# A change to a kernel

A Trainium2 kernel in Tile for eight cores. Each change is traced through the code before it is run; then its result is given, and at the end why.

## The reference

~~~python
import jax, jax.numpy as jnp
from jax import lax
import numpy as np
D_MODEL = 1024
BATCH = 1
SEQ = 1024
DEPTH = 1
N_META = 16
HEAD_DIM = 64
MIX_WIDTH = D_MODEL
W_A = MIX_WIDTH // 2
W_B = MIX_WIDTH - W_A
N_HEADS_A = W_A // HEAD_DIM
N_HEADS_B = W_B // HEAD_DIM
CONV_A_WIDTH = 3
CONV_B_WIDTH = 31
IN_PROJ_WIDTH = 3 * W_A + 2 * W_B
D_FF = ((8 * D_MODEL // 3 + 255) // 256) * 256
RMS_EPS = 1e-6
LN_EPS = 1e-5
kernel_name = "hybrid_shortconv_conformer_block"
def rms_norm(x, g):
    xf = x.astype(jnp.float32)
    y = xf * lax.rsqrt(jnp.mean(xf * xf, axis=-1, keepdims=True) + RMS_EPS)
    return (y * g.astype(jnp.float32)).astype(x.dtype)
def layer_norm(x, g, b):
    xf = x.astype(jnp.float32)
    mu = jnp.mean(xf, axis=-1, keepdims=True)
    var = jnp.mean(jnp.square(xf - mu), axis=-1, keepdims=True)
    y = (xf - mu) * lax.rsqrt(var + LN_EPS)
    return (y * g.astype(jnp.float32) + b.astype(jnp.float32)).astype(x.dtype)
def causal_depthwise_conv(u, w):
    k = w.shape[0]
    return lax.conv_general_dilated(
        u, w[:, None, :].astype(u.dtype),
        window_strides=(1,), padding=[(k - 1, 0)],
        dimension_numbers=("NWC", "WIO", "NWC"),
        feature_group_count=u.shape[-1])
def mixer(xn, w_in, conv_a_w, conv_b_w, conv_b_bias, ln_b_gain, ln_b_bias, w_out):
    h = jnp.einsum("btd,de->bte", xn, w_in)
    b_gate, c_gate, h_a, glu_val, glu_gate = jnp.split(
        h, [W_A, 2 * W_A, 3 * W_A, 3 * W_A + W_B], axis=-1)
    y_a = b_gate * causal_depthwise_conv(c_gate * h_a, conv_a_w)
    g = glu_val * jax.nn.sigmoid(glu_gate)
    z = causal_depthwise_conv(g, conv_b_w) + conv_b_bias.astype(g.dtype)
    y_b = jax.nn.silu(layer_norm(z, ln_b_gain, ln_b_bias))
    y = jnp.concatenate([y_a, y_b], axis=-1)
    return jnp.einsum("bte,ed->btd", y, w_out)
def swiglu(xn, w_gate, w_up, w_down):
    a = jnp.einsum("btd,df->btf", xn, w_gate)
    u = jnp.einsum("btd,df->btf", xn, w_up)
    return jnp.einsum("btf,fd->btd", jax.nn.silu(a) * u, w_down)
def setup_float32(seed: int = 0) -> dict:
    key = jax.random.key(0)
    ks = jax.random.split(key, 20)
    f32 = jnp.float32
    def nrm(k, shape, scale):
        return jax.random.normal(k, shape, f32) * scale
    def gain(k, n):
        return jnp.ones((DEPTH, n), f32) + 0.05 * jax.random.normal(k, (DEPTH, n), f32)
    return {
        "x": jax.random.normal(ks[0], (BATCH, SEQ, D_MODEL), f32),
        "meta_tokens": nrm(ks[1], (N_META, D_MODEL), 1.0),
        "pre_mix_norm": gain(ks[2], D_MODEL),
        "w_in": nrm(ks[3], (DEPTH, D_MODEL, IN_PROJ_WIDTH), D_MODEL ** -0.5),
        "conv_a_w": nrm(ks[4], (DEPTH, CONV_A_WIDTH, W_A), CONV_A_WIDTH ** -0.5),
        "conv_b_w": nrm(ks[5], (DEPTH, CONV_B_WIDTH, W_B), CONV_B_WIDTH ** -0.5),
        "conv_b_bias": nrm(ks[6], (DEPTH, W_B), 0.02),
        "ln_b_gain": gain(ks[7], W_B),
        "ln_b_bias": nrm(ks[8], (DEPTH, W_B), 0.02),
        "w_out": nrm(ks[9], (DEPTH, MIX_WIDTH, D_MODEL), MIX_WIDTH ** -0.5),
        "post_mix_norm": gain(ks[10], D_MODEL),
        "pre_ffn_norm": gain(ks[11], D_MODEL),
        "w_gate": nrm(ks[12], (DEPTH, D_MODEL, D_FF), D_MODEL ** -0.5),
        "w_up": nrm(ks[13], (DEPTH, D_MODEL, D_FF), D_MODEL ** -0.5),
        "w_down": nrm(ks[14], (DEPTH, D_FF, D_MODEL), D_FF ** -0.5),
        "post_ffn_norm": gain(ks[15], D_MODEL),
    }
def reference_float32(x, meta_tokens, pre_mix_norm, w_in, conv_a_w, conv_b_w, conv_b_bias,
              ln_b_gain, ln_b_bias, w_out, post_mix_norm, pre_ffn_norm,
              w_gate, w_up, w_down, post_ffn_norm):
    b = x.shape[0]
    meta = jnp.broadcast_to(meta_tokens[None].astype(x.dtype), (b, N_META, x.shape[-1]))
    h = jnp.concatenate([meta, x], axis=1)
    for l in range(DEPTH):
        mix = mixer(rms_norm(h, pre_mix_norm[l]), w_in[l], conv_a_w[l], conv_b_w[l],
                    conv_b_bias[l], ln_b_gain[l], ln_b_bias[l], w_out[l])
        h = h + rms_norm(mix, post_mix_norm[l])
        ff = swiglu(rms_norm(h, pre_ffn_norm[l]), w_gate[l], w_up[l], w_down[l])
        h = h + rms_norm(ff, post_ffn_norm[l])
    return h[:, N_META:, :]
_drawn_inputs = setup_float32
def setup_float32(seed=0):
    import zlib
    import numpy as np
    out = dict(_drawn_inputs(seed))
    spreads = {}
    factors = {'conv_b_bias': 3.372, 'ln_b_bias': 6.503}
    for name, (base, spread) in spreads.items():
        noise = np.random.default_rng([zlib.crc32(name.encode()), seed]).standard_normal(out[name].shape)
        drawn = base * np.exp(spread * noise) if base else spread * noise
        out[name] = __import__('jax').numpy.asarray(drawn.astype(out[name].dtype))
    for name, factor in factors.items():
        out[name] = (out[name] * factor).astype(out[name].dtype)
    return out
def setup_inputs():
    return {k: jnp.asarray(v).astype(jnp.bfloat16) for k, v in setup_float32(0).items()}
def reference(**inputs):
    out = reference_float32(**{k: v.astype(jnp.float32) for k, v in inputs.items()})
    return jax.tree.map(lambda v: v.astype(jnp.bfloat16), out)
~~~

## The kernel

This version passes the check below.

~~~python
import ml_dtypes
import numpy as np
import concourse.bass as bass
from concourse import mybir
from concourse.libnrt import logical_to_physical_core_id
from concourse.replica_groups import get_dma_mask_from_physical
BF = mybir.dt.bfloat16
F32 = mybir.dt.float32
I32 = mybir.dt.int32
ACT = mybir.ActivationFunctionType
ALU = mybir.AluOpType
POOL = mybir.EngineType.Pool
SP = mybir.EngineType.SP
ACTE = mybir.EngineType.Activation
D = 1024
TOK = 128
HALO = 32
NT = TOK + HALO
DFF = 1408
KT = D // 128
FT = DFF // 128
RMS_EPS = 1e-6
LN_EPS = 1e-5
ARMS = 256
def input_shard_spec():
    return {
        "w_gate": (None, None, "hbm"),
        "w_up": (None, None, "hbm"),
        "w_down": (None, "hbm", None),
    }
def core_of(arm, rank):
    logical = arm.logical - arm.logical % 8 + rank
    me = int(arm) % 128
    phys = logical_to_physical_core_id(logical, arm.node_id_4)
    return phys % 8, get_dma_mask_from_physical(me, phys)
def constants():
    p = np.arange(128)[:, None]
    ident = (p == np.arange(128)[None]).astype(np.float32)
    ident2 = (p % 64 == np.arange(64)[None]).astype(np.float32)
    blk = (p // 64 == np.arange(128)[None] // 64) / 512.0
    sel = np.zeros((128, 2, 33), np.float32)
    for pi in range(2):
        for m in range(32):
            k = 30 - (m - pi)
            if 0 <= k <= 30:
                sel[k, pi, m] = 0.5
        sel[31, pi, 32] = 1.0
    hal = np.zeros((128, 32), np.float32)
    for t in range(32):
        hal[t, t] = 1.0
    for t in range(16):
        hal[32 + t, 16 + t] = 1.0
    return np.concatenate([ident, ident2, blk, sel.reshape(128, 66), hal], axis=1).astype(ml_dtypes.bfloat16)
def kernel(tc, ins, outs):
    nc = tc.nc
    V, S, G, T = nc.vector, nc.scalar, nc.gpsimd, nc.tensor
    with (
        tc.manual_schedule(),
        tc.sbuf_pool(name="const", bufs=1) as cp,
        tc.sbuf_pool(name="wts", bufs=1) as wp,
        tc.sbuf_pool(name="act", bufs=1) as ap,
        tc.sbuf_pool(name="work", bufs=3) as kp,
        tc.sbuf_pool(name="tiny", bufs=4) as tp,
        tc.psum_pool(name="psum", bufs=8) as pp,
    ):
        def psum(shape, dt=F32):
            return pp.tile(shape, dt, tag="ps", name="ps")
        const_t = nc.inline_tensor(constants(), name="const_bf")
        masks = np.ones((8, 48), np.float32)
        masks[0, :32] = 0.0
        masks[1:, 32:] = 0.0
        mask_t = nc.inline_tensor(masks, name="halo_masks")
        cst = cp.tile([128, 418], BF, name="cst")
        ident, ident2, blk = cst[:, 0:128], cst[:, 128:192], cst[:, 192:320]
        sel = cst[0:32, 320:386].rearrange("k (a m) -> k a m", a=2)
        hal = cst[0:48, 386:418]
        cmb = cp.tile([128, 256], F32, name="cmb")
        w_in = wp.tile([128, 5, KT, 512], BF, name="w_in", tag="early")
        w_in_src = ins["w_in"][0].rearrange("(k p) (s e) -> p s k e", p=128, s=5)
        w_out = wp.tile([128, KT, D], BF, name="w_out")
        w_out_src = ins["w_out"][0].rearrange("(k p) d -> p k d", p=128)
        w_g = wp.tile([128, KT, DFF], BF, name="w_g")
        w_u = wp.tile([128, KT, DFF], BF, name="w_u")
        gsrc = ins["w_gate"][0].rearrange("(k p) f -> p k f", p=128)
        usrc = ins["w_up"][0].rearrange("(k p) f -> p k f", p=128)
        xt = ap.tile([128, D], BF, name="xt")
        xhm = ap.tile([48, D], BF, name="xhm")
        msk = cp.tile([48, 1], F32, name="msk")
        x2 = ins["x"][0]
        for arm in tc.SwitchCoreId([SP], n=ARMS):
            r = arm.logical % 8
            nc.sync.dma_start(out=xt[:], in_=x2[r * TOK:(r + 1) * TOK, :])
        for arm in tc.SwitchCoreId([ACTE], n=ARMS):
            r = arm.logical % 8
            h = (r * TOK + (D - HALO)) % D
            S.dma_start(out=xhm[0:HALO, :], in_=x2[h:h + HALO, :])
            S.dma_start(out=msk[:], in_=mask_t[r:r + 1, :].rearrange("o p -> p o"))
        S.dma_start(out=cst[:], in_=const_t[:, :])
        S.dma_start(out=xhm[HALO:48, :], in_=ins["meta_tokens"][:, :])
        hg = [ap.tile([128, 512], BF, name=f"hg{o}") for o in range(2)]
        wbn = cp.tile([32, 512], BF, name="wbn")
        prm = cp.tile([5, 512], BF, name="prm")
        gns = cp.tile([8, 128], BF, name="gns")
        G.dma_start(out=gns[:], in_=ins["pre_mix_norm"][0].rearrange("(k p) -> k p", p=128))
        gpm, gpr = [cp.tile([128, 512], BF, name=nm) for nm in ("gpm", "gpr")]
        for t, nm in ((gpm, "post_mix_norm"), (gpr, "pre_ffn_norm")):
            V.memset(t[:], 0.0)
            for h in range(2):
                G.dma_start(out=t[h * 64:(h + 1) * 64:32, :],
                            in_=ins[nm][0:1, h * 512:(h + 1) * 512].broadcast_to([2, 512]))
        G.dma_start(out=wbn[0:31, :], in_=ins["conv_b_w"][0])
        G.dma_start(out=wbn[31:32, :], in_=ins["conv_b_bias"][0:1, :])
        G.dma_start(out=prm[0:3, :], in_=ins["conv_a_w"][0])
        G.dma_start(out=prm[3:4, :], in_=ins["ln_b_gain"][0:1, :])
        G.dma_start(out=prm[4:5, :], in_=ins["ln_b_bias"][0:1, :])
        for lo, hi in ((0, 2), (2, 4), (4, 8)):
            nc.sync.dma_start(out=w_in[:, 4, lo:hi], in_=w_in_src[:, 4, lo:hi])
        for s in (3, 1, 2, 0):
            for c in (slice(0, 256), slice(256, 512)):
                nc.sync.dma_start(out=w_in[:, s, :, c], in_=w_in_src[:, s, :, c])
        def halves(name, src, parts=2):
            t = cp.tile([128, D // parts], BF, name=name)
            for h in range(parts):
                n = 128 // parts
                nc.sync.dma_start(
                    out=t[h * n:(h + 1) * n, :],
                    in_=src[0:1, h * (D // parts):(h + 1) * (D // parts)].broadcast_to([n, D // parts]))
            return t
        for lo, hi in ((0, 4), (4, 6), (6, 8)):
            nc.sync.dma_start(out=w_out[:, lo:hi], in_=w_out_src[:, lo:hi])
        def ffn_loads(*cols):
            for lo, hi in cols:
                for w, src in ((w_g, gsrc), (w_u, usrc)):
                    for k in range(0, KT, 2):
                        nc.sync.dma_start(out=w[:, k:k + 2, lo:hi], in_=src[:, k:k + 2, lo:hi])
        ffn_loads((0, 256), (256, 512))
        ones = cp.tile([128, 128], BF, name="ones")
        V.memset(ones[:], 1.0)
        eps = cp.tile([128, 2], F32, name="eps")
        V.memset(eps[:, 0:1], RMS_EPS)
        V.memset(eps[:, 1:2], LN_EPS)
        mhalf = cp.tile([128, 1], F32, name="mhalf")
        V.memset(mhalf[:], -0.5)
        ss0 = cp.tile([128, 4], F32, name="ss0")
        V.memset(ss0[:], 1.0)
        junk_a = cp.tile([128, 8], F32, name="junk_a")
        tables = []
        def act_table(fn):
            tables.append(fn)
            S.activation(junk_a[:, len(tables) - 1:len(tables)], eps[:, 0:1], fn)
        act_table(ACT.Sqrt)
        def keep_warm(n):
            warm = psum([128, 128])
            for _ in range(n):
                T.matmul(warm[:], ones[:], ones[:], start=True, stop=True)
        keep_warm(32)
        xn = ap.tile([128, D], BF, name="xn")
        junk1 = kp.tile([128, D], BF, tag="junk", name="junk", bufs=1)
        S.activation(junk1[:, 0:512], xt[:, 0:512], ACT.Square, accum_out=ss0[:, 0:1])
        V.scalar_tensor_tensor(out=xn[:, 0:512], in0=xt[:, 512:1024], scalar=1.0, in1=xt[:, 512:1024],
                               op0=ALU.mult, op1=ALU.mult, accum_out=ss0[:, 1:2])
        V.tensor_scalar(out=ss0[:, 2:3], in0=ss0[:, 1:2], scalar1=1.0 / D, scalar2=RMS_EPS,
                        op0=ALU.mult, op1=ALU.add)
        rt0 = cp.tile([128, 2], F32, name="rt0")
        rs0 = cp.tile([128, 2], F32, name="rs0")
        gcol_ps = psum([128, 8])
        T.matmul(gcol_ps[:], gns[:], ident[0:8, 0:8], start=True, stop=True)
        keep_warm(8)
        gcol = cp.tile([128, 8], F32, name="gcol")
        S.activation(rt0[:, 0:1], ss0[:, 0:1], ACT.Sqrt, scale=1.0 / D, bias=ss0[:, 2:3])
        V.reciprocal(rs0[:, 0:1], rt0[:, 0:1])
        xhn = ap.tile([48, D], BF, name="xhn")
        for h in range(2):
            cs_ = slice(h * 512, (h + 1) * 512)
            V.tensor_scalar(out=xn[:, cs_], in0=xt[:, cs_], scalar1=rs0[:, 0:1], scalar2=None, op0=ALU.mult)
        V.tensor_copy(out=gcol[:], in_=gcol_ps[:])
        junk1 = kp.tile([128, D], BF, tag="junk", name="junk", bufs=1)
        S.activation(junk1[0:48, :], xhm[:], ACT.Square, accum_out=ss0[0:48, 3:4])
        S.activation(rt0[0:48, 1:2], ss0[0:48, 3:4], ACT.Sqrt, scale=1.0 / D, bias=eps[0:48, 0:1])
        xT = ap.tile([128, KT, NT], BF, name="xT")
        tp0, tp1, tph = psum([128, 4, 128]), psum([128, 4, 128]), psum([128, KT, HALO])
        for k in range(KT):
            T.matmul((tp1 if k % 2 else tp0)[:, k // 2, :], xn[:, k * 128:(k + 1) * 128], ident,
                     start=True, stop=True)
        V.tensor_tensor(out=xT[:, 0:4:2, HALO:], in0=tp0[:, 0:2],
                        in1=gcol[:, 0:4:2].unsqueeze(2).broadcast_to([128, 2, 128]), op=ALU.mult)
        for k in (1, 3, 5, 7):
            S.activation(xT[:, k, HALO:], tp1[:, k // 2, :], ACT.Copy, scale=gcol[:, k:k + 1])
        V.tensor_tensor(out=xT[:, 4:8:2, HALO:], in0=tp0[:, 2:4],
                        in1=gcol[:, 4:8:2].unsqueeze(2).broadcast_to([128, 2, 128]), op=ALU.mult)
        V.reciprocal(rs0[0:48, 1:2], rt0[0:48, 1:2])
        V.tensor_scalar(out=xhn[:], in0=xhm[:], scalar1=rs0[0:48, 1:2], scalar2=msk[:],
                        op0=ALU.mult, op1=ALU.mult)
        for t in (gpm, gpr):
            V.stream_shuffle(t[:].bitcast(F32), t[:].bitcast(F32), [0] * 32)
        tap = psum([128, 8, 33])
        def halo_T():
            for k in range(KT):
                T.matmul(tph[:, k, :], xhn[:, k * 128:(k + 1) * 128], hal, start=True, stop=True)
            V.tensor_tensor(out=xT[:, :, 0:HALO], in0=tph[:], in1=gcol[:].unsqueeze(2).broadcast_to([128, KT, HALO]),
                            op=ALU.mult)
        toe = wp.tile([128, 8, 16, 2, 64], BF, name="toe", tag="toe")
        def build_toe(g, eng):
            eng.tensor_tensor(
                out=toe[:, g].rearrange("p j o (c d) -> p (j o) c d", d=2),
                in0=wt2[:, g].unsqueeze(2).broadcast_to([128, 32, 32, 2]),
                in1=ident2.rearrange("p (c d) -> p c d", d=2).unsqueeze(1).broadcast_to([128, 32, 32, 2]),
                op=ALU.mult,
            )
        def in_proj(sec, g, off):
            ps = psum([128, NT])
            for k in range(KT):
                T.matmul(ps[:, off:], w_in[:, sec, k, g * 128:(g + 1) * 128], xT[:, k, off:],
                         start=(k == 0), stop=(k == KT - 1))
            return ps
        gg = ap.tile([128, 8, NT // 2], BF, name="gg")
        gates = [psum([128, NT]) for _ in range(4)]
        def gate(k, c):
            for g in range(4):
                T.matmul(gates[g][:, c], w_in[:, 4, k, g * 128:(g + 1) * 128], xT[:, k, c],
                         start=(k == 0), stop=(k == KT - 1))
        wt2 = cp.tile([128, 8, 32, 2], BF, name="wt2")
        zbias = cp.tile([128, 8], F32, name="zbias")
        def taps():
            for pi in range(2):
                for g in range(8):
                    T.matmul(tap[pi * 64:(pi + 1) * 64, g, :], wbn[:, g * 64:(g + 1) * 64], sel[:, pi, :],
                             start=True, stop=True)
            S.copy(out=wt2[:], in_=tap[:, :, 0:32].unsqueeze(3).broadcast_to([128, 8, 32, 2]))
            S.copy(out=zbias[:].unsqueeze(2), in_=tap[:, :, 32:33])
            act_table(ACT.Tanh)
        for k in range(KT):
            gate(k, slice(HALO, NT))
            if k == 2:
                taps()
            if k == 5:
                halo_T()
        for k in range(KT):
            gate(k, slice(0, HALO))
        build_toe(6, G)
        build_toe(7, G)
        for h in range(2):
            G.tensor_copy(out=cmb[:, h * 64:(h + 1) * 64], in_=ident2)
        for a in range(4):
            r = slice(a * 32, (a + 1) * 32)
            G.tensor_copy(out=cmb[r, 128:256].rearrange("p (b c) -> p b c", b=4),
                          in_=ident[r, r].unsqueeze(1).broadcast_to([32, 4, 32]))
        xr = [ap.tile([128, 512], BF, name=f"xr{o}") for o in range(2)]
        xg = [ap.tile([128, 512], F32, name=f"xg{o}") for o in range(2)]
        gmr = ap.tile([128, 512], F32, name="gmr")
        for o in range(2):
            for h in range(2):
                G.tensor_copy(out=xr[o][h * 64:(h + 1) * 64, :],
                              in_=xt[o * 64:(o + 1) * 64, h * 512:(h + 1) * 512])
        G.tensor_mul(gmr[:], gpm[:], gpr[:])
        G.tensor_mul(xg[0][:], xr[0][:], gpr[:])
        th = []
        for g in range(4):
            t = ap.tile([128, NT], BF, name=f"th{g}")
            S.activation(t[:], gates[g][:], ACT.Tanh, scale=0.5)
            th.append(t)
        act_table(ACT.Sqrt)
        def glu_b(g):
            ps = in_proj(3, g, 0)
            for hh in range(2):
                rows = slice(hh * 64, (hh + 1) * 64)
                for p in range(2):
                    V.scalar_tensor_tensor(
                        out=gg[p * 64:(p + 1) * 64, 2 * g + hh, :],
                        in0=th[g][rows, p::2], scalar=1.0, in1=ps[rows, p::2],
                        op0=ALU.add, op1=ALU.mult)
        build_toe(0, V)
        build_toe(1, V)
        build_toe(2, V)
        glu_b(0)
        glu_b(1)
        build_toe(3, V)
        glu_b(2)
        glu_b(3)
        build_toe(4, V)
        cs = []
        A0 = HALO - 2
        for g in range(4):
            pc = in_proj(1, g, A0)
            t = ap.tile([128, NT], BF, name=f"cs{g}")
            S.copy(out=t[:, A0:], in_=pc[:, A0:])
            cs.append(t)
        pps = psum([128, 4, 5])
        for g in range(4):
            T.matmul(pps[:, g, :], prm[:, g * 128:(g + 1) * 128], ident[0:5, 0:5], start=True, stop=True)
        pcol = cp.tile([128, 4, 5], F32, name="pcol")
        S.copy(out=pcol[:], in_=pps[:])
        z = ap.tile([128, 8, 64], BF, name="z")
        zq = ap.tile([128, 8, 64], BF, name="zq")
        NB = HALO // 2
        def conv(q):
            for g in ((0, 1, 2, 3) if q == 0 else (6, 7, 4, 5)):
                pz = psum([128, 64])
                for j in range(16):
                    T.matmul(pz[:], toe[:, g, j].rearrange("p o c -> p (o c)"),
                             gg[:, g, NB - j:NB - j + 64], start=(j == 0), stop=(j == 15))
                S.activation(z[:, g, :], pz[:], ACT.Identity, bias=zbias[:, g:g + 1])
        conv(0)
        build_toe(5, V)
        S.activation(zq[:, 0:4], z[:, 0:4], ACT.Square)
        ya = [ap.tile([128, TOK], F32, name=f"ca{g}") for g in range(4)]
        for gp in (0, 2):
            us = []
            for g in (gp, gp + 1):
                ph = in_proj(2, g, A0)
                u = kp.tile([128, NT], BF, tag="u", name="u")
                V.tensor_mul(u[:, A0:], cs[g][:, A0:], ph[:, A0:])
                us.append(u)
            for g, u in zip((gp, gp + 1), us):
                S.activation(ya[g][:], u[:, A0:NT - 2], ACT.Copy, scale=pcol[:, g, 0:1])
            for j in (1, 2):
                for g, u in zip((gp, gp + 1), us):
                    V.scalar_tensor_tensor(out=ya[g][:], in0=u[:, A0 + j:NT - 2 + j], scalar=pcol[:, g, j:j + 1],
                                           in1=ya[g][:], op0=ALU.mult, op1=ALU.add)
        conv(1)
        S.activation(zq[:, 4:8], z[:, 4:8], ACT.Square)
        pst = psum([128, 2, 64])
        def stats(lo, hi):
            for g in range(lo, hi):
                T.matmul(pst[:, 0, :], blk, z[:, g, :], start=(g == 0), stop=(g == 7))
        def stats2(lo, hi):
            for g in range(lo, hi):
                T.matmul(pst2[:], blk, zq[:, g, :], start=(g == 0), stop=(g == 7))
        pst2 = psum([128, 64])
        yT = ap.tile([128, 8, TOK], BF, name="yT")
        pbs = []
        def b_proj(g):
            pb = psum([128, TOK])
            for k in range(KT):
                T.matmul(pb[:], w_in[:, 0, k, g * 128:(g + 1) * 128], xT[:, k, HALO:],
                         start=(k == 0), stop=(k == KT - 1))
            bs = kp.tile([128, TOK], BF, tag="bs", name="bs", bufs=4)
            return pb, bs
        def b_evac(g, pb, bs, eng):
            if eng is S:
                S.copy(out=bs[:], in_=pb[:])
            else:
                V.tensor_copy(out=bs[:], in_=pb[:])
            G.tensor_mul(yT[:, g, :], ya[g][:], bs[:])
        mu = pst[:, 0, :]
        m2 = ap.tile([128, 64], F32, name="m2")
        zc = ap.tile([128, 8, 64], F32, name="zc")
        var = ap.tile([128, 64], F32, name="var")
        sd = ap.tile([128, 64], F32, name="sd")
        rs = ap.tile([128, 64], F32, name="rs")
        zn = ap.tile([128, 8, 64], BF, name="zn")
        stats(0, 4)
        stats2(0, 4)
        b_evac(0, *b_proj(0), S)
        stats(4, 8)
        stats2(4, 8)
        S.activation(m2[:], mu, ACT.Square)
        V.tensor_sub(var[:], pst2[:], m2[:])
        V.tensor_scalar(out=var[:], in0=var[:], scalar1=0.0, scalar2=None, op0=ALU.max)
        V.tensor_sub(zc[:], z[:], mu.unsqueeze(1).broadcast_to([128, 8, 64]))
        b_evac(1, *b_proj(1), S)
        S.activation(sd[:], var[:], ACT.Sqrt, bias=eps[:, 1:2])
        act_table(ACT.Silu)
        V.reciprocal(rs[:], sd[:])
        b_evac(2, *b_proj(2), V)
        pb3 = b_proj(3)
        for gp in range(2):
            g4 = slice(gp * 4, (gp + 1) * 4)
            V.tensor_mul(zn[:, g4, :], zc[:, g4, :], rs[:].unsqueeze(1).broadcast_to([128, 4, 64]))
            if gp == 0:
                b_evac(3, *pb3, V)
        def shuffle(gp):
            zs = psum([128, 2, 2, 64])
            for p in range(2):
                for hh in range(2):
                    T.matmul(zs[hh * 64:(hh + 1) * 64, :, p, :], ident[:, p * 64:(p + 1) * 64],
                             zn[:, gp * 4 + hh:(gp + 1) * 4:2, :], start=True, stop=True)
            for j in range(2):
                g = gp * 2 + j
                S.activation(yT[:, 4 + g, :].rearrange("c (t p) -> c t p", p=2),
                             zs[:, j].rearrange("c p t -> c t p"), ACT.Silu,
                             scale=pcol[:, g, 3:4], bias=pcol[:, g, 4:5])
        late = wp.tile([128, 5 * KT * 512], BF, name="late", tag="early")
        w_d = late[:, 0:FT * D].rearrange("p (i d) -> p i d", i=FT)
        aT = late[:, FT * D:FT * (D + 256)].rearrange("p (i t) -> p i t", i=FT)
        rest = late[:, FT * (D + 256):FT * (D + 256) + 6144]
        hres = [rest[:, o * 1024:(o + 1) * 1024].bitcast(F32) for o in range(2)]
        mixr = [rest[:, 2048 + o * 1024:3072 + o * 1024].bitcast(F32) for o in range(2)]
        mixg = [rest[:, 4096 + o * 512:4608 + o * 512] for o in range(2)]
        mixs = [rest[:, 5120 + o * 512:5632 + o * 512] for o in range(2)]
        dsrc = ins["w_down"][0].rearrange("(k p) d -> p k d", p=128)
        HTo = ap.tile([128, 2, 4, 2, 64], BF, name="HTo")
        HTp = ap.tile([128, 2, 4, 2, 64], BF, name="HTp")
        rp0 = ap.tile([128, 512], BF, name="rp0")
        rpq = [ap.tile([128, 256], BF, name=f"rpq{o}") for o in range(2)]
        got = wp.tile([128, 4, 8, 256], BF, name="got", tag="toe")
        got0 = got[:, 0:2].rearrange("p a r c -> p (a r c)").rearrange("p (r c) -> p r c", r=8)
        gotq = [got[:, 2], got[:, 3]]
        r2c = ap.tile([128, 2], F32, name="r2c")
        r2p = ap.tile([128, 2], F32, name="r2p")
        shared = [HTp, r2p, rp0, *rpq, got]
        with tc.collective(replica_groups=[list(range(8))], shared_outs=[t[:] for t in shared], sems=10) as cc:
            own, reads = cc.sems[9], []
            def to_pair(dst, src, sem):
                reads.append(src)
                for arm in tc.SwitchCoreId([POOL], n=ARMS):
                    pnc, mask = core_of(arm, (arm.logical % 8) ^ 1)
                    cc.remote_dma(dst, src, remote_sem=sem, pid=pnc, routing_id=arm.pa.rid, dma_engine_mask=mask,
                                  local_sem=own)
                cc.wait_inc(sem, 16, acquire=[dst])
            def out_proj(ps, o, ks):
                for k in ks:
                    for h in range(2):
                        T.matmul(ps[h * 64:(h + 1) * 64, :], yT[:, k, o * 64:(o + 1) * 64],
                                 w_out[:, k, h * 512:(h + 1) * 512], start=(k == 0), stop=(k == KT - 1))
            def tiny(nm):
                return tp.tile([128, 1], F32, tag=nm, name=nm, bufs=4)
            def sumsq(src, n=512):
                junk = kp.tile([128, D], BF, tag="junk", name="junk", bufs=1)
                ss = tiny("ss")
                S.activation(junk[:, :n], src, ACT.Square, accum_out=ss[:])
                return ss
            def combine(ss, four=False):
                pt = psum([128, 1])
                T.matmul(pt[:], cmb[:, 128:256] if four else cmb[:, 0:128], ss[:], start=True, stop=True)
                return pt
            def inv_root(pt):
                rt = tiny("rt")
                S.activation(rt[:], pt[:], ACT.Sqrt, scale=1.0 / D, bias=eps[:, 0:1])
                r = tiny("r")
                V.reciprocal(r[:], rt[:])
                return r
            mix = [psum([128, 512]) for o in range(2)]
            V.memset(mixr[0][0:1, 0:1], 0.0)
            def mean_sq(ss, ms=None):
                pt = combine(ss)
                ms = tiny("ms") if ms is None else ms
                V.tensor_scalar(out=ms[:], in0=pt[:], scalar1=1.0 / D, scalar2=RMS_EPS, op0=ALU.mult, op1=ALU.add)
                return ms
            halfc = [slice(0, 256), slice(256, 512)]
            r1 = [tiny("r1") for _ in range(2)]
            def post_norm(o, ss):
                V.tensor_mul(mixr[o][:, halfc[0]], mix[o][:, halfc[0]], gmr[:, halfc[0]])
                ms = mean_sq(ss)
                V.tensor_mul(mixr[o][:, halfc[1]], mix[o][:, halfc[1]], gmr[:, halfc[1]])
                G.tensor_tensor(out=r1[o][:], in0=ms[:], in1=mhalf[:], op=ALU.pow)
                if o == 0:
                    G.tensor_mul(xg[1][:], xr[1][:], gpr[:])
                for c in halfc:
                    V.scalar_tensor_tensor(out=hg[o][:, c], in0=mixr[o][:, c], scalar=r1[o][:], in1=xg[o][:, c],
                                           op0=ALU.mult, op1=ALU.add)
            def transposed(o, hc):
                ps = psum([128, 2, 2, 64])
                for kk in range(2):
                    c = (hc * 2 + kk) * 128
                    T.matmul(ps[:, kk].rearrange("p h t -> p (h t)"), hg[o][:, c:c + 128], ident,
                             start=True, stop=True)
                S.copy(out=HTo[:, o, hc * 2:hc * 2 + 2], in_=ps[:])
            def send_half(o):
                to_pair(HTp[:, o], HTo[:, o], cc.sems[o])
            out_proj(mix[0], 0, [0])
            out_proj(mix[1], 1, [0])
            shuffle(0)
            out_proj(mix[0], 0, [1, 2])
            shuffle(1)
            out_proj(mix[0], 0, [3, 4])
            out_proj(mix[1], 1, [1])
            out_proj(mix[0], 0, [5, 6, 7])
            ss = sumsq(mix[0][:])
            out_proj(mix[1], 1, [2, 3, 4])
            post_norm(0, ss)
            out_proj(mix[1], 1, [5, 6, 7])
            ss = sumsq(mix[1][:])
            transposed(0, 0)
            post_norm(1, ss)
            transposed(0, 1)
            send_half(0)
            def gate_up(i, ps, H, o=None, js=(0, 1)):
                cols = slice(i * 128, (i + 1) * 128)
                base = 128 * (H is HTp)
                for j in js:
                    w = (w_g, w_u)[j]
                    for k in (0, 1, 4, 5, 2, 3, 6, 7):
                        if o is None:
                            rhs, dst = H[:, :, k % 4, k // 4, :], ps[:, j, base:base + 128]
                        else:
                            rhs, dst = H[:, o, k % 4, k // 4, :], ps[:, j, base + o * 64:base + (o + 1) * 64]
                        T.matmul(dst, w[:, k, cols], rhs, start=(k == 0), stop=(k == 7))
            r2b = ap.tile([128, 256], F32, name="r2b")
            aus = {}
            def glu_a(i, ps):
                t = kp.tile([128, 2, 256], F32, tag="au", name="au", bufs=3)
                V.tensor_mul(t[:], ps[:], r2b[:].unsqueeze(1).broadcast_to([128, 2, 256]))
                sg = kp.tile([128, 256], BF, tag="sg", name="sg")
                S.activation(sg[:], t[:, 0, :], ACT.Silu)
                aus[i] = (sg, t)
            def glu_b2(i):
                sg, t = aus.pop(i)
                V.tensor_mul(aT[:, i, :], sg[:], t[:, 1, :])
            def glu(i, ps):
                glu_a(i, ps)
                if i:
                    glu_b2(i - 1)
            def row_of(col):
                w = kp.tile([128, 128], F32, tag="bc", name="bc", bufs=2)
                V.tensor_scalar(out=w[:], in0=ones[:], scalar1=col, scalar2=0.5, op0=ALU.mult, op1=ALU.mult)
                return w
            def spread(w, dst):
                T.matmul(dst, w[:], cmb[:, 0:64], start=True, stop=True)
            EARLY = 4
            early = [psum([128, 2, 256]) for _ in range(EARLY)]
            gate_up(0, early[0], HTo, 0)
            gate_up(1, early[1], HTo, 0)
            for o in range(2):
                S.copy(out=mixs[o], in_=mix[o][:])
            gate_up(2, early[2], HTo, 0, [0])
            gate_up(3, early[3], HTo, 0, [0])
            transposed(1, 0)
            transposed(1, 1)
            send_half(1)
            G.memset(w_g[0:1, 0, 512:513], 0.0)
            ffn_loads((512, 768), (768, 1024), (1024, 1408))
            ssb = [None, None]
            for o in range(2):
                V.tensor_mul(mixg[o], mixs[o], gpm[:])
                V.scalar_tensor_tensor(out=hres[o], in0=mixg[o], scalar=r1[o][:], in1=xr[o][:],
                                       op0=ALU.mult, op1=ALU.add)
                ssb[o] = sumsq(hres[o])
            gate_up(0, early[0], HTo, 1)
            gate_up(1, early[1], HTo, 1)
            for o in (0, 1):
                gate_up(2, early[2], HTo, o, [1])
                gate_up(3, early[3], HTo, o, [1])
            for i in (2, 3):
                gate_up(i, early[i], HTo, 1, [0])
            ms2 = cp.tile([128, 2], F32, name="ms2")
            for o in range(2):
                mean_sq(ssb[o], ms2[:, o:o + 1])
            G.tensor_tensor(out=r2c[:], in0=ms2[:], in1=mhalf[:].broadcast_to([128, 2]), op=ALU.pow)
            gate_up(0, early[0], HTp, 0)
            gate_up(1, early[1], HTp, 0)
            to_pair(r2p[:], r2c[:], cc.sems[8])
            G.memset(w_d[0:1, 0, 0:1], 0.0)
            nc.sync.dma_start(out=w_d[:, 0:6], in_=dsrc[:, 0:6])
            nc.sync.dma_start(out=w_d[:, 6:11], in_=dsrc[:, 6:11])
            gpf = halves("gpf", ins["post_ffn_norm"])
            gpq = halves("gpq", ins["post_ffn_norm"], 4)
            gate_up(0, early[0], HTp, 1)
            gate_up(1, early[1], HTp, 1)
            gate_up(2, early[2], HTp)
            gate_up(3, early[3], HTp)
            rows_ps = psum([128, 256])
            spread(row_of(r2c[:, 0:1]), rows_ps[:, 0:64])
            spread(row_of(r2c[:, 1:2]), rows_ps[:, 64:128])
            spread(row_of(r2p[:, 0:1]), rows_ps[:, 128:192])
            spread(row_of(r2p[:, 1:2]), rows_ps[:, 192:256])
            S.copy(out=r2b[:], in_=rows_ps[:])
            for i in range(EARLY):
                glu(i, early[i])
            for i in range(EARLY, FT):
                ps = psum([128, 2, 256])
                gate_up(i, ps, HTo)
                gate_up(i, ps, HTp)
                glu(i, ps)
            glu_b2(FT - 1)
            act_table(ACT.Sqrt)
            hq = [ap.tile([128, 256], F32, name=f"hq{o}") for o in range(2)]
            for o in range(2):
                for q in range(4):
                    src = (q // 2) * 64 + o * 32
                    G.tensor_copy(out=hq[o][q * 32:(q + 1) * 32, :],
                                  in_=hres[1][src:src + 32, (q % 2) * 256:(q % 2 + 1) * 256])
            def down(t0, parts, extra=None, midway=None):
                n, w = 128 // parts, D // parts
                ps = psum([128, w])
                for i in range(FT):
                    for q in range(parts):
                        T.matmul(ps[q * n:(q + 1) * n, :], aT[:, i, t0:t0 + n], w_d[:, i, q * w:(q + 1) * w],
                                 start=(i == 0), stop=(i == FT - 1 and extra is None), tile_position=(0, q * n))
                    if i == 6 and midway is not None:
                        midway()
                if extra is not None:
                    for q in range(parts):
                        T.matmul(ps[q * n:(q + 1) * n, :], ident[:, q * n:(q + 1) * n], extra[:],
                                 start=False, stop=True, tile_position=(0, q * n))
                return ps
            def partial(ps, t0, dst, sem):
                part = ap.tile([128, ps.shape[-1]], BF, name=f"part{t0}")
                V.tensor_copy(out=part[:], in_=ps[:])
                to_pair(dst[:], part[:], sem)
                return part
            pid2 = nc.partition_id(engines=[mybir.EngineType.SP, mybir.EngineType.Activation])
            def norm_a(ps, g):
                w = g.shape[-1]
                ss = sumsq(ps[:], w)
                fg = kp.tile([128, 512], F32, tag="fg", name="fg", bufs=2)
                V.tensor_mul(fg[:, :w], ps[:], g[:])
                return ss, fg
            def norm_b(pt, fg, res, got, sem):
                w = res.shape[-1]
                r = inv_root(pt)
                fin = ap.tile([128, w], BF, name=f"fin{sem}")
                V.scalar_tensor_tensor(out=fin[:], in0=fg[:, :w], scalar=r[:], in1=res[:],
                                       op0=ALU.mult, op1=ALU.add)
                for arm in tc.SwitchCoreId([POOL], n=ARMS):
                    rank = arm.logical % 8
                    pnc, mask = core_of(arm, 0)
                    if rank == 0:
                        G.tensor_copy(out=got[:, 0, :], in_=fin[:])
                        cc.wait_inc(cc.sems[sem], 3 * 16 + 4 * 8, acquire=[got])
                    else:
                        cc.remote_dma(got[:, rank, :], fin[:], remote_sem=cc.sems[sem], pid=pnc,
                                      routing_id=arm.pa.rid, dma_engine_mask=mask, local_sem=own)
                return fin
            pts = {}
            partial(down(128, 2), 0, rp0, cc.sems[2])
            p0 = down(0, 2, rp0)
            ss, fg0 = norm_a(p0, gpf)
            def mid0():
                pts[0] = combine(ss)
            p = down(192, 4, None, mid0)
            fin0 = norm_b(pts[0], fg0, hres[0], got0, 5)
            part1 = partial(p, 64, rpq[0], cc.sems[3])
            part2 = partial(down(224, 4), 96, rpq[1], cc.sems[4])
            p1 = down(64, 4, rpq[0])
            ss, fg1 = norm_a(p1, gpq)
            def mid1():
                pts[1] = combine(ss, True)
            p2 = down(96, 4, rpq[1], mid1)
            fin1 = norm_b(pts[1], fg1, hq[0], gotq[0], 6)
            ss, fg2 = norm_a(p2, gpq)
            fin2 = norm_b(combine(ss, True), fg2, hq[1], gotq[1], 7)
            for arm in tc.SwitchCoreId([POOL], n=ARMS):
                n = 0 if arm.logical % 8 == 0 else bin(core_of(arm, 0)[1]).count("1")
                cc.wait_inc(own, len(reads) * 16 + 3 * n, block_collective=True,
                            acquire_for_writing=[*reads, *([f[:] for f in (fin0, fin1, fin2)] if n else [])])
        rows = outs[0][0].rearrange("(r t) d -> t r d", t=TOK)
        with tc.If(pid2 == 0):
            for h, eng in enumerate((nc.sync, S)):
                eng.dma_start(out=rows[0:64, :, h * 512:(h + 1) * 512], in_=got0[h * 64:(h + 1) * 64])
        for o in range(2):
            r0 = 64 + o * 32
            with tc.If(pid2 == 0):
                for q in range(4):
                    (S if q % 2 else nc.sync).dma_start(out=rows[r0:r0 + 32, :, q * 256:(q + 1) * 256],
                                                        in_=gotq[o][q * 32:(q + 1) * 32])
~~~

## The check

Each version is built for the chip and then run in the instruction-level simulator with its race detector on. The run must end, and the outputs must be finite and agree with the reference within bounds. A version can fail by a data race, a semaphore race, a deadlock, NaN or inf, wrong values, a read of memory that it has not written, or a refusal by the build. The simulator fills memory that was never written with NaN and refuses most reads of bytes that still belong to an earlier tile. Tile gives a tile its slot at its first write; tiles of one tag take their slots in the order in which the code first writes them, while other ready work may be reordered; a deadlock over slots is found when the kernel is built.

## Change 1, to the kernel above

~~~diff
--- before.py
+++ after.py
@@ -87,32 +87,43 @@
         xhm = ap.tile([48, D], BF, name="xhm")
         msk = cp.tile([48, 1], F32, name="msk")
         x2 = ins["x"][0]
+        ones = cp.tile([128, 128], BF, name="ones")
+        V.memset(ones[:], 1.0)
         for arm in tc.SwitchCoreId([SP], n=ARMS):
             r = arm.logical % 8
+            h = (r * TOK + (D - HALO)) % D
             nc.sync.dma_start(out=xt[:], in_=x2[r * TOK:(r + 1) * TOK, :])
+            nc.sync.dma_start(out=xhm[0:HALO, :], in_=x2[h:h + HALO, :])
+        eps = cp.tile([128, 2], F32, name="eps")
+        V.memset(eps[:, 0:1], RMS_EPS)
+        V.memset(eps[:, 1:2], LN_EPS)
+        junk_a = cp.tile([128, 8], F32, name="junk_a")
+        tables = []
+        def act_table(fn):
+            tables.append(fn)
+            S.activation(junk_a[:, len(tables) - 1:len(tables)], eps[:, 0:1], fn)
+        act_table(ACT.Sqrt)
+        S.dma_start(out=cst[:], in_=const_t[:, :])
         for arm in tc.SwitchCoreId([ACTE], n=ARMS):
             r = arm.logical % 8
-            h = (r * TOK + (D - HALO)) % D
-            S.dma_start(out=xhm[0:HALO, :], in_=x2[h:h + HALO, :])
             S.dma_start(out=msk[:], in_=mask_t[r:r + 1, :].rearrange("o p -> p o"))
-        S.dma_start(out=cst[:], in_=const_t[:, :])
-        S.dma_start(out=xhm[HALO:48, :], in_=ins["meta_tokens"][:, :])
         hg = [ap.tile([128, 512], BF, name=f"hg{o}") for o in range(2)]
         wbn = cp.tile([32, 512], BF, name="wbn")
         prm = cp.tile([5, 512], BF, name="prm")
         gns = cp.tile([8, 128], BF, name="gns")
+        G.dma_start(out=xhm[HALO:48, :], in_=ins["meta_tokens"][:, :])
         G.dma_start(out=gns[:], in_=ins["pre_mix_norm"][0].rearrange("(k p) -> k p", p=128))
+        G.dma_start(out=wbn[0:31, :], in_=ins["conv_b_w"][0])
+        G.dma_start(out=wbn[31:32, :], in_=ins["conv_b_bias"][0:1, :])
+        G.dma_start(out=prm[0:3, :], in_=ins["conv_a_w"][0])
+        G.dma_start(out=prm[3:4, :], in_=ins["ln_b_gain"][0:1, :])
+        G.dma_start(out=prm[4:5, :], in_=ins["ln_b_bias"][0:1, :])
         gpm, gpr = [cp.tile([128, 512], BF, name=nm) for nm in ("gpm", "gpr")]
         for t, nm in ((gpm, "post_mix_norm"), (gpr, "pre_ffn_norm")):
             V.memset(t[:], 0.0)
             for h in range(2):
                 G.dma_start(out=t[h * 64:(h + 1) * 64:32, :],
                             in_=ins[nm][0:1, h * 512:(h + 1) * 512].broadcast_to([2, 512]))
-        G.dma_start(out=wbn[0:31, :], in_=ins["conv_b_w"][0])
-        G.dma_start(out=wbn[31:32, :], in_=ins["conv_b_bias"][0:1, :])
-        G.dma_start(out=prm[0:3, :], in_=ins["conv_a_w"][0])
-        G.dma_start(out=prm[3:4, :], in_=ins["ln_b_gain"][0:1, :])
-        G.dma_start(out=prm[4:5, :], in_=ins["ln_b_bias"][0:1, :])
         for lo, hi in ((0, 2), (2, 4), (4, 8)):
             nc.sync.dma_start(out=w_in[:, 4, lo:hi], in_=w_in_src[:, 4, lo:hi])
         for s in (3, 1, 2, 0):
@@ -134,21 +145,10 @@
                     for k in range(0, KT, 2):
                         nc.sync.dma_start(out=w[:, k:k + 2, lo:hi], in_=src[:, k:k + 2, lo:hi])
         ffn_loads((0, 256), (256, 512))
-        ones = cp.tile([128, 128], BF, name="ones")
-        V.memset(ones[:], 1.0)
-        eps = cp.tile([128, 2], F32, name="eps")
-        V.memset(eps[:, 0:1], RMS_EPS)
-        V.memset(eps[:, 1:2], LN_EPS)
         mhalf = cp.tile([128, 1], F32, name="mhalf")
         V.memset(mhalf[:], -0.5)
         ss0 = cp.tile([128, 4], F32, name="ss0")
         V.memset(ss0[:], 1.0)
-        junk_a = cp.tile([128, 8], F32, name="junk_a")
-        tables = []
-        def act_table(fn):
-            tables.append(fn)
-            S.activation(junk_a[:, len(tables) - 1:len(tables)], eps[:, 0:1], fn)
-        act_table(ACT.Sqrt)
         def keep_warm(n):
             warm = psum([128, 128])
             for _ in range(n):
@@ -191,8 +191,6 @@
         V.reciprocal(rs0[0:48, 1:2], rt0[0:48, 1:2])
         V.tensor_scalar(out=xhn[:], in0=xhm[:], scalar1=rs0[0:48, 1:2], scalar2=msk[:],
                         op0=ALU.mult, op1=ALU.mult)
-        for t in (gpm, gpr):
-            V.stream_shuffle(t[:].bitcast(F32), t[:].bitcast(F32), [0] * 32)
         tap = psum([128, 8, 33])
         def halo_T():
             for k in range(KT):
@@ -252,8 +250,6 @@
             for h in range(2):
                 G.tensor_copy(out=xr[o][h * 64:(h + 1) * 64, :],
                               in_=xt[o * 64:(o + 1) * 64, h * 512:(h + 1) * 512])
-        G.tensor_mul(gmr[:], gpm[:], gpr[:])
-        G.tensor_mul(xg[0][:], xr[0][:], gpr[:])
         th = []
         for g in range(4):
             t = ap.tile([128, NT], BF, name=f"th{g}")
@@ -301,6 +297,10 @@
                              gg[:, g, NB - j:NB - j + 64], start=(j == 0), stop=(j == 15))
                 S.activation(z[:, g, :], pz[:], ACT.Identity, bias=zbias[:, g:g + 1])
         conv(0)
+        for t in (gpm, gpr):
+            V.stream_shuffle(t[:].bitcast(F32), t[:].bitcast(F32), [0] * 32)
+        G.tensor_mul(gmr[:], gpm[:], gpr[:])
+        G.tensor_mul(xg[0][:], xr[0][:], gpr[:])
         build_toe(5, V)
         S.activation(zq[:, 0:4], z[:, 0:4], ACT.Square)
         ya = [ap.tile([128, TOK], F32, name=f"ca{g}") for g in range(4)]
~~~

### Trace

1. The hunks, in order.
 - Setup: `ones`, `eps`, `junk_a`, `tables`, `act_table` and the first `act_table(ACT.Sqrt)` move above most loads. The load of `xhm[0:HALO]` moves from the ACT queue to the SP queue, inside the SP switch. `cst` is issued before the ACT switch. `xhm[HALO:48]` goes from ACT to Pool. The `wbn` and `prm` loads go ahead of the `gpm`/`gpr` loads on Pool.
 - The old definitions of `ones`, `eps`, `junk_a`, `act_table` are removed.
 - The two `stream_shuffle` calls leave the place before `tap`.
 - `gmr` and `xg[0]` multiplies leave the Pool block after `xr`.
 - Both come back after `conv(0)`, before `build_toe(5, V)`.

2. Names. Is anything used before it is bound? `h` in the SP arm is computed there from `r`; `x2`, `xhm` and `xt` are bound above. `act_table` uses `eps`, `junk_a` and `tables`, all bound just above the call. `keep_warm` reads `ones`, now earlier. `cp` and `ap` are open. `mhalf` and `ss0` stay before their readers. Closed.

3. Halo load. For r=0, h = (0+992)%1024 = 992, rows 992:1024; r=1 gives 1120%1024 = 96, rows 96:128; r=7 gives 1888%1024 = 864, rows 864:896. These are the old values. SP rows 0:32 and Pool rows 32:48 of `xhm` are disjoint. The reader `S.activation(junk1[0:48, :], xhm[:], ACT.Square, ...)` now depends on an SP DMA and a Pool DMA. Tile tracks RAW dependences from the tile access history and makes the semaphores. Can a DMA inside a switch arm be waited for outside it? `xt` already is written by SP in that switch and read by `S.activation(junk1[:, 0:512], xt[:, 0:512], ...)`, and every arm issues the same two loads, so counts agree across arms. Dtypes are BF to BF, so neither Pool nor SP casts.

4. ACT table at the start. `S.activation(junk_a[:, 0:1], eps[:, 0:1], fn)` reads `eps` column 0, written by `V.memset(eps[:, 0:1], RMS_EPS)` before it. Vector and ACT are different engines, with a tracked dependence. Next on ACT come the `cst` load and the `msk` load, neither depending on later work. No cycle: the Vector memset waits for nothing. Column index len-1 = 0 as before; later calls give columns 1, 2, 3 and so on, within 8.

5. Pool loads. The order `xhm`, `gns`, `wbn`, `prm`, then `gpm`/`gpr`. The last two wait on `V.memset(t[:], 0.0)`, a WAW that is tracked. `wbn` and `prm` destinations are full and disjoint: rows 0:31 plus 31; 0:3, 3, 4.

6. Shuffle moved. Does anyone read `gpm` or `gpr` between the old and the new place? The lines `G.tensor_mul(gmr[:], gpm[:], gpr[:])` and `G.tensor_mul(xg[0][:], xr[0][:], gpr[:])` moved too and follow the shuffles. `xg[1]` is made in `post_norm`, and `V.tensor_mul(mixg[o], mixs[o], gpm[:])` is later still. The shuffle copies partition 0 of each 32 to all; the loads write rows 0, 32, 64, 96 through `t[h*64:(h+1)*64:32]`. Values equal.

7. Does Vector or Pool wait in a circle? Vector order is now: `build_toe(4, V)`, shuffle gpm, shuffle gpr, `build_toe(5, V)`. The shuffles wait on Pool DMAs issued at the very start, ahead of `build_toe(6, G)`. Pool's `gmr` waits on Vector's shuffles. Vector before those waits on `glu_b` PSUM from PE and ACT tanh; none of that needs Pool's work after `xr`. `toe` groups 6 and 7 from Pool are needed by `conv(1)`, issued earlier on Pool. Pool's next work is `b_evac`'s `G.tensor_mul(yT...)`, later. No cycle.

8. Same-engine hazards. Pool `xg[0]` reads `xr[0]`, which Pool copied across cores from `xt`; the Trainium skill's GPSIMD page says consecutive Pool instructions do not synchronise the cores, so a wait is needed. Tile tracks that RAW dependence. `gmr` and `xg[0]` first readers are in `post_norm`, after.

9. Slots. No tile of the tags `ps`, `junk`, `u`, `bs` is reordered; `conv(0)` ends its `pz` use before the shuffles, which touch no PSUM. `cp` and `ap` have bufs=1 with distinct names; sizes are unchanged, so space is unchanged though first writes come earlier. `toe` and `early` tags are untouched.

10. Two-input quadrants: `gmr`, `gpm`, `gpr` all start at partition 0, as do `xr[0]` and `xg[0]`. The shuffle has one input, start 0, in place, as before.

11. The riskiest new access is the `xhm` square on ACT, whose bytes now come from two other queues; it is closed by step 3's tracked dependence. Next is the late shuffle, closed because both Pool readers moved behind it. No fault was found, so the forecast is a pass.

Verdict before the run: it passes the check (chance of passing: 93 in 100).

### Result

The version passed the check.

## Why change 1 passed

A near version gave wrong values:

~~~text
AssertionError: relative error 5.695858e-01 > 2e-2
assert 0.5695858271753043 < 0.02
~~~

From that version to this one:

~~~diff
--- before.py
+++ after.py
@@ -251,6 +251,4 @@
                 G.tensor_copy(out=xr[o][h * 64:(h + 1) * 64, :],
                               in_=xt[o * 64:(o + 1) * 64, h * 512:(h + 1) * 512])
-        G.tensor_mul(gmr[:], gpm[:], gpr[:])
-        G.tensor_mul(xg[0][:], xr[0][:], gpr[:])
         th = []
         for g in range(4):
@@ -302,4 +300,6 @@
         for t in (gpm, gpr):
             V.stream_shuffle(t[:].bitcast(F32), t[:].bitcast(F32), [0] * 32)
+        G.tensor_mul(gmr[:], gpm[:], gpr[:])
+        G.tensor_mul(xg[0][:], xr[0][:], gpr[:])
         build_toe(5, V)
         S.activation(zq[:, 0:4], z[:, 0:4], ACT.Square)
~~~

The loads `t[h * 64:(h + 1) * 64:32, :]` fill only rows 0, 32, 64 and 96 of `gpm` and `gpr`; `V.memset(t[:], 0.0)` leaves the other 124 rows at zero. Only `V.stream_shuffle(..., [0] * 32)` spreads each row over its 32 partitions. The change moves both shuffles to after `conv(0)`, so the easiest break is a reader left at the old place. It holds because `G.tensor_mul(gmr[:], gpm[:], gpr[:])` and `G.tensor_mul(xg[0][:], xr[0][:], gpr[:])` moved too and stand just after the shuffles. The rule comes from Tile's dependence tracking: code order decides which write a read sees.

The near version differs only in those two lines, still at the old place. There the multiplies read memset zeros and the shuffles become later writes that wait for them. No race and no unwritten read exists, so only numbers change: `gmr` is zero on 124 of 128 rows, so both `hg` lose their mix term there, and `hg[0]` also loses `xg[0]`. `xg[1]` is made later in `post_norm` and is whole. The wrong `hg` feeds the FFN, and the message gives a relative error of 0.57 against 0.02.

On a chip. No chip run of this version is shown, and a pass in the simulator leaves that open.

The trace in hindsight. The forecast was right. Step 6 decided it: it asked who reads `gpm` or `gpr` between the old and new places and found both multiplies moved along.

Step 9 is false in "`conv(0)` ends its `pz` use before the shuffles": that is code order only. `pz` is read on ACT and the shuffles run on Vector over other buffers, so nothing printed orders them; the slot conclusion stands, since the shuffles touch no PSUM.

Step 11 ranks the `xhm` square first. The near version's run shows a break at the late shuffle, which step 11 ranks second with the right closing line. The pass settles in the simulator the doubts over the `xhm` queues and the Vector and Pool handoff.

To carry over. When an in-place fill over a zeroed buffer is moved later, list every reader between the old and new places, because a reader left ahead gets valid zeros and raises neither a race nor an unwritten-read error.
